# A change to a kernel

A Trainium2 kernel in raw Bass. Each change is traced through the code before it is run; then its result is given, and at the end why.

## The inputs

From the reference program:

~~~python
D_MODEL = 1024
BATCH = 1
SEQ = 512
DEPTH = 1
CHUNK = 64
D_MIX = D_MODEL
RET_WIDTH = D_MIX // 2
RET_HEADS = 4
RET_HEAD_DIM = RET_WIDTH // RET_HEADS
POOL_WIDTH = D_MIX - RET_WIDTH
POOL_WINDOWS = (2, 4, 8, 16)
POOL_GROUPS = len(POOL_WINDOWS)
POOL_GROUP_WIDTH = POOL_WIDTH // POOL_GROUPS
D_IN = 4 * RET_WIDTH + POOL_WIDTH
ROPE_BASE = 10000.0
N_EXPERTS = 32
TOP_K = 4
D_FF_EXPERT = D_MODEL
SWIGLU_LIMIT = 7.0
SWIGLU_ALPHA = 1.702
MOE_BLOCK = 128
EPS = 1e-6
kernel_name = "hybrid_retention_pool_moe_block"
_drawn_inputs = setup_inputs
def setup_inputs(seed: int = 0) -> dict:
    key = jax.random.key(seed)
    ks = jax.random.split(key, 16)
    f32 = jnp.float32
    L, E, D, F = DEPTH, N_EXPERTS, D_MODEL, D_FF_EXPERT
    return {
        "x": jax.random.normal(ks[0], (BATCH, SEQ, D), f32),
        "norm_mix_w": 1.0 + 0.02 * jax.random.normal(ks[1], (L, D), f32),
        "w_in": jax.random.normal(ks[2], (L, D, D_IN), f32) * D ** -0.5,
        "ret_norm_w": 1.0 + 0.02 * jax.random.normal(ks[3], (L, RET_WIDTH), f32),
        "w_pool": jax.random.normal(ks[4], (L, POOL_GROUPS, POOL_GROUP_WIDTH, POOL_GROUP_WIDTH), f32) * POOL_GROUP_WIDTH ** -0.5,
        "pool_scale": 1.0 + 0.02 * jax.random.normal(ks[5], (L, POOL_WIDTH), f32),
        "w_out": jax.random.normal(ks[6], (L, D_MIX, D), f32) * D_MIX ** -0.5,
        "norm_ffn_w": 1.0 + 0.02 * jax.random.normal(ks[7], (L, D), f32),
        "w_router": jax.random.normal(ks[8], (L, D, E), f32) * D ** -0.5,
        "b_router": 0.01 * jax.random.normal(ks[9], (L, E), f32),
        "w_gu": jax.random.normal(ks[10], (L, E, D, 2 * F), f32) * D ** -0.5,
        "b_gu": 0.02 * jax.random.normal(ks[11], (L, E, 2 * F), f32),
        "w_down": jax.random.normal(ks[12], (L, E, F, D), f32) * F ** -0.5,
        "b_down": 0.02 * jax.random.normal(ks[13], (L, E, D), f32),
        "norm_final_w": 1.0 + 0.02 * jax.random.normal(ks[14], (D,), f32),
    }
def setup_inputs(seed=0):
    import zlib
    import numpy as np
    out = dict(_drawn_inputs(seed))
    spreads = {}
    factors = {'ret_norm_w': 3.325, 'b_gu': 6.197, 'b_down': 7.044, 'norm_final_w': 2.87}
    for name, (base, spread) in spreads.items():
        noise = np.random.default_rng([zlib.crc32(name.encode()), seed]).standard_normal(out[name].shape)
        drawn = base * np.exp(spread * noise) if base else spread * noise
        out[name] = __import__('jax').numpy.asarray(drawn.astype(out[name].dtype))
    for name, factor in factors.items():
        out[name] = (out[name] * factor).astype(out[name].dtype)
    return out
~~~

## The kernel

This version passes the check below. Parts that the changes do not touch are left out, as marked.

~~~python
from contextlib import ExitStack
import concourse.bass as bass
from concourse import mybir
ALU = mybir.AluOpType
ACT = mybir.ActivationFunctionType
AX_X = mybir.AxisListType.X
F32 = mybir.dt.float32
BF16 = mybir.dt.bfloat16
F16 = mybir.dt.float16
I32 = mybir.dt.int32
U32 = mybir.dt.uint32
P = 128
CAP = 88
EPS = 1e-6
TOP_K = 4
WINDOWS = (2, 4, 8, 16)
LIMIT = 7.0
ALPHA = 1.702
CHUNK = 64
SCALE_X = 16.0
SCALE_W = 32.0
SCALE_A = 64.0
SCALE_G = 1024.0
UNSCALE = 1.0 / (SCALE_X * SCALE_W)
def build_program(nc, x, norm_mix_w, w_in, ret_norm_w, w_pool, pool_scale, w_out, norm_ffn_w, w_router,
                  b_router, w_gu, b_gu, w_down, b_down, norm_final_w, rope, decay, small, out):
    _, S, D = x.shape
    E = w_router.shape[2]
    F = w_down.shape[2]
    NT = S // P
    KD = D // P
    W = w_in.shape[2] // 5
    H = W // P
# ... lines 34 to 40 stand in the diff
    RAW = CH // 2
    SLOT = 2 * F
    GB = 4
    PER = NF // GB
    assert D == F and W == 512 and H == 4 and NT == 4 and GU_CH == 8 and S == 512 and PER * CAP <= 512 and CAP <= P - E
    acc = nc.dram_tensor("acc", [DUMMY, D], F32, kind="Internal").ap()
    nothing = nc.dram_tensor("nothing", [1, P], F32, kind="Internal").ap()
    with ExitStack() as ctx:
        def sb(name, shape, dt=F32):
            return ctx.enter_context(nc.sbuf_tensor(name, shape, dt))
        def sem(name):
            return ctx.enter_context(nc.semaphore(name))
        ring = sb("ring", [P, CH, SLOT])
        arena = sb("arena", [P, 24160])
        at = [0]
        def region(cols):
            at[0] += cols
            return arena[:, at[0] - cols:at[0]]
        x_sb = region(NT * D).rearrange("p (t d) -> p t d", t=NT)
        reg_h = region(KD * S)
        reg_vg = region(2048 + 2048 + 2560)
        reg_d = region(2048)
        reg_r = region(2048)
        reg_p = region(2112 + 1056 + 2048)
        hT = reg_h.bitcast(F16).rearrange("p (i k s) -> p i k s", i=2, k=KD)
        mixT = reg_h.rearrange("p (k s) -> p k s", k=KD)
        v_sb = reg_vg[:, 0:2048].rearrange("p (t c) -> p t c", t=NT)
        gate_sb = reg_vg[:, 2048:4096].rearrange("p (t c) -> p t c", t=NT)
        sT = reg_vg[:, 4096:6656].rearrange("p (b c) -> p b c", b=2)
        xn1 = reg_vg[:, 0:2048].rearrange("p (b c) -> p b c", b=2)
        nm_row = reg_vg[:, 2048:3072]
        dec = reg_d.rearrange("p (h c) -> p h c", h=H)
        rope_c = reg_r[:, 0:512].rearrange("p (t c) -> p t c", t=NT)
        rope_s = reg_r[:, 512:1024].rearrange("p (t c) -> p t c", t=NT)
        rot = reg_r[:, 1024:2048].rearrange("p (b c) -> p b c", b=2)
        PADS = 16
        pT = reg_p[:, 0:2112].rearrange("p (g c) -> p g c", g=H)
        psum_a = reg_p[:, 2112:2112 + 528]
        psum_b = reg_p[:, 2640:2640 + 528]
        mixtok = reg_p[:, 3168:5216].rearrange("p (h c) -> p h c", h=H)
        qT = ring[:, 10, :].rearrange("p (h s) -> p h s", h=H)
        kT = ring[:, 11, :].rearrange("p (h s) -> p h s", h=H)
        bgu_raw = mixtok[:, 0, :]
        parts = reg_vg[:, 0:4096].bitcast(F16).rearrange("p (i t d) -> p i t d", i=2, t=NT)
        nf_row = reg_vg[:, 4096:5120]
        h2T = reg_d.rearrange("p (b k c) -> p b k c", b=2, k=KD)
        xn2 = reg_r.rearrange("p (b c) -> p b c", b=2)
        xT = reg_h[:, 0:2 * KD * CAP].bitcast(F16).rearrange("p (q i k c) -> p q i k c", q=2, i=2, k=KD)
        actT = reg_h[:, 1408:1408 + KD * CAP].bitcast(F16).rearrange("p (i k c) -> p i k c", i=2, k=KD)
        gub = reg_h[:, 2112:2112 + NF * CAP].rearrange("p (b h c) -> p b h c", b=GB, h=2)
        sig = reg_d[:, 1024:1024 + KD * CAP].rearrange("p (b c) -> p b c", b=GB)
        yT = reg_r[:, 1024:1024 + KD * CAP].rearrange("p (k c) -> p k c", k=KD)
        y_row = reg_p[:, 1024:2048]
        onehot = reg_p[:, 2048:2048 + NT * CAP // 2].bitcast(F16).rearrange("p (t c) -> p t c", t=NT)
        is_kth = reg_p[:, 2304:2816].rearrange("p (t k e) -> p t k e", t=NT, k=TOP_K)
        of_kth = reg_p[:, 2816:3328].rearrange("p (t k e) -> p t k e", t=NT, k=TOP_K)
        o_row = ring[:, 4:6, :].rearrange("p s (a d) -> p (s a) d", a=2)
        BD = P - E
        y_last = reg_p[:, 3328:4352]
        wg = reg_p[:, 4352:4352 + NT * P].rearrange("p (t c) -> p t c", t=NT)
        gdense = wg[:, :, BD:P]
        wgT = reg_d[:, 512:512 + S]
        fin_w = reg_r[:, 0:1024]
        sm = sb("sm", [P, small.shape[1]])
        ident = sm[:, 0:128]
        tri_f = sm[:, 128:256]
# ... lines 107 to 112 stand in the diff
        ones = sb("ones", [P, P], BF16)
        wp_sb = sb("wp_sb", [P, H, P])
        wr_sb = sb("wr_sb", [P, KD, E])
        br_sb = sb("br_sb", [P, E])
        rw_sb = sb("rw_sb", [P, W])
        bguT = sb("bguT", [P, E, NF])
        ps_w = sb("ps_w", [P, H])
        eps_t = sb("eps_t", [P, 1])
        ss = sb("ss", [P, 16, 4])
        var = sb("var", [P, 16, 4])
        std = sb("std", [P, 16, 4])
        rstd = sb("rstd", [P, 16, 4])
        nwt = sb("nwt", [P, 4])
        logit = sb("logit", [P, NT, E])
        top8 = sb("top8", [P, NT, 8])
        idx8 = sb("idx8", [P, NT, 8], U32)
        idxf = sb("idxf", [P, NT, 8])
        negmax = sb("negmax", [P, NT])
        expo = sb("expo", [P, NT, TOP_K])
        esum = sb("esum", [P, NT])
        einv = sb("einv", [P, NT])
        gates = sb("gates", [P, NT, TOP_K])
        chosen = sb("chosen", [P, NT, E])
        chosen_b = sb("chosen_b", [P, NT, E], BF16)
        rank1 = sb("rank1", [P, E, NT])
        meta = sb("meta", [P, E, NT, 3], F16)
        slot_meta = sb("slot_meta", [P, E + 1, 3])
        slot_gate = sb("slot_gate", [P, E + 1])
        slot_place = sb("slot_place", [P, E + 1])
        slot_row = sb("slot_row", [P, 1], U32)
        count_i = sb("count_i", [P, E], I32)
        count_max = sb("count_max", [P, 1])
        count_max_i = sb("count_max_i", [P, 1], I32)
        ps = ctx.enter_context(nc.psum_tensor("ps", [P, 8, 512], F32))
        wide = [("z", n) for n in range(16)]
        for h in range(H):
            wide += [("pv", h), ("z", 16 + h)]
        wide += [("pool", g) for g in range(H)] + [("out", m) for m in range(2 * NT)]
        turned = [("x", t, i) for t in range(NT) for i in range(2)]
        turned += [("qk", n) for n in range(2)] + [("bgu", j) for j in range(4)] + [("qk", n) for n in range(2, 8)]
        turned += [("s", h, i) for h in range(H) for i in range(NT)]
        turned += [("mix", h) for h in range(H)]
# ... lines 155 to 158 left out
        for first, order in ((0, wide), (4, turned)):
            for n, key in enumerate(order):
                bank_of[key], turn_of[key] = first + n % 4, n // 4
# ... lines 162 to 181 left out
        small_loaded = sem("small_loaded")
# ... lines 183 to 216 left out
        pool_step = sem("pool_step")
        window_ready = sem("window_ready")
        pooled_ready = sem("pooled_ready")
        pool_done = sem("pool_done")
        out_done = sem("out_done")
        x2_ready = sem("x2_ready")
        xn2_ready = sem("xn2_ready")
        hi_ready = sem("hi_ready")
        parts_ready = sem("parts_ready")
        h2_turned = sem("h2_turned")
        logits_done = sem("logits_done")
        top_ready = sem("top_ready")
        exp_ready = sem("exp_ready")
        chosen_ready = sem("chosen_ready")
        pos_done = sem("pos_done")
        dve_step = sem("dve_step")
        routed = sem("routed")
        nf_loaded = sem("nf_loaded")
        counts_ready = sem("counts_ready")
        slot_loaded = [sem(f"slot_loaded{s}") for s in range(RAW)]
        high_ready = sem("high_ready")
        low_ready = sem("low_ready")
        act32_ready = sem("act32_ready")
        ah_ready = sem("ah_ready")
        chunk_used = sem("chunk_used")
        onehot_ready = sem("onehot_ready")
        gathered = sem("gathered")
        xT_ready = sem("xT_ready")
        gu_taken = sem("gu_taken")
        glu_ready = sem("glu_ready")
        lin_ready = sem("lin_ready")
        prod_ready = sem("prod_ready")
        sig_ready = sem("sig_ready")
        act_ready = sem("act_ready")
        yT_ready = sem("yT_ready")
        row_turned = sem("row_turned")
        row_ready = sem("row_ready")
        meta_made = sem("meta_made")
        meta_done = sem("meta_done")
        meta_ready = sem("meta_ready")
# ... lines 257 to 262 stand in the diff
        more = {k: sem(f"more_{k}") for k in ("high", "low", "used", "onehot", "gathered", "xT", "biased",
                                              "glu", "lin", "prod", "sig", "act32", "ah", "act", "yT", "turned",
                                              "row", "stored", "meta_done", "meta", "slot_gate", "slot_place", "slot_row")}
        more_loaded = [sem(f"more_loaded{s}") for s in range(RAW)]
        passed = sem("passed")
        tail_loaded = sem("tail_loaded")
        wg_turned = sem("wg_turned")
        wgT_ready = sem("wgT_ready")
        pad_cleared = sem("pad_cleared")
        bias_done = sem("bias_done")
        acc_ready = sem("acc_ready")
        out_ready = sem("out_ready")
        out_stored = sem("out_stored")
        xt_d = x[0].rearrange("(t p) d -> p t d", p=P)
        out_d = out[0].rearrange("(t p) d -> p t d", p=P)
        win_cols = [0, 1, 3, 2, 4]
        WIN_RAW = (0, 2, 4, 0, 2)
        WIN_SPLIT = (6, 8, 6, 8, 0)
        def win(c):
            return ring[:, WIN_RAW[c]:WIN_RAW[c] + 2, :].rearrange("p s c -> p (s c)")
        def win_split(c):
            return ring[:, WIN_SPLIT[c]:WIN_SPLIT[c] + 2, :].bitcast(F16)
        def win_half(a, half):
            return a[..., half * KD * W // 2:(half + 1) * KD * W // 2]
        def wout(k):
            j = (k + 4) % 8
            return ring[:, 4 + j // 2, (j % 2) * D:(j % 2 + 1) * D]
        def phase(c):
            return (c - DN_CH) % RAW
        def nth(s, c):
            return CH * s + c - DN_CH
        def load_gu(sp, k, e, slot):
            return sp.dma_start(ring[:, slot, :],
                                w_gu[0, bass.ds(e, 1), k * P:(k + 1) * P, :].rearrange("a p c -> (a p) c"))
        def load_dn(sp, j, e, slot):
            src = w_down[0, bass.ds(e, 1), 2 * j * P:2 * (j + 1) * P, :].rearrange("a (j p) c -> p (a j) c", p=P)
            return sp.dma_start(ring[:, slot, :].rearrange("p (j c) -> p j c", j=2), src)
        def split_of(slot):
            return ring[:, RAW + (slot + 2) % RAW, :].bitcast(F16).rearrange("p (i c) -> p i c", i=2)
# ... lines 302 to 321 left out
        def pe_meta(pe, e):
            for t in range(NT):
                mm = pe.matmul(MISC[0:CAP, 1, 4 * CAP:4 * CAP + 3], onehot[:, t, :],
                               meta[:, bass.ds(e, 1), t, :].rearrange("p a c -> p (a c)"),
                               start=(t == 0), stop=(t == NT - 1), skip_group_check=True)
            return mm
        def gu_tile(b, j):
            return 2 * b + j if j < 2 else NF // 2 + 2 * b + j - 2
        def pe_gu(pe, slot, q, k, b):
            for j in range(PER):
                f = gu_tile(b, j)
                mm = product(pe, GU[:, b, j * CAP:(j + 1) * CAP], split_of(slot), f * P, xT[:, q], k,
                             k == 0 and j == 0, k == KD - 1)
            return mm
        def pe_down(pe, slot, f):
            for d in range(KD):
                mm = product(pe, YT[:, d // 4, (d % 4) * CAP:(d % 4 + 1) * CAP], split_of(slot),
                             (f % 2) * D + d * P, actT, f, f == 0 and d % 4 == 0, f == KD - 1)
            return mm
        def pe_turn_rows(pe):
            for d in range(KD):
                mm = pe.transpose(MISC[0:CAP, d // 4, (d % 4) * P:(d % 4 + 1) * P], yT[:, d, :], ident)
            return mm
        def dve_onehot(dve, e, first_rank):
            return dve.tensor_tensor(
                onehot, ranks[:, bass.ds(first_rank, CAP)].unsqueeze(1).to_broadcast([P, NT, CAP]),
                rank1[:, bass.ds(e, 1), :].rearrange("p a t -> p (a t)").unsqueeze(2).to_broadcast([P, NT, CAP]),
                ALU.is_equal)
        def act_xT(act, q, i):
            src = (MISC if i == 0 else YT)[:, :, 0:4 * CAP]
            return act.activation(xT[:, q, i].rearrange("p (a k) c -> p a (k c)", a=2), src, ACT.Copy)
        def act_meta(act, e):
            return act.activation(slot_meta[0:CAP, bass.ds(e, 1), :].rearrange("p a c -> p (a c)"),
                                  MISC[0:CAP, 1, 4 * CAP:4 * CAP + 3], ACT.Copy)
        def pool_slot_gate(pool, e):
            return pool.tensor_tensor(slot_gate[0:CAP, bass.ds(e, 1)],
                                      slot_meta[0:CAP, bass.ds(e, 1), 0:1].rearrange("p a c -> p (a c)"),
                                      slot_meta[0:CAP, bass.ds(e, 1), 1:2].rearrange("p a c -> p (a c)"), ALU.add)
        def pool_slot_place(pool, e, b):
            return pool.tensor_tensor(slot_place[0:CAP, bass.ds(e, 1)],
                                      slot_meta[0:CAP, bass.ds(e, 1), 2:3].rearrange("p a c -> p (a c)"),
                                      slot_base[0:CAP, bass.ds(b, 1)], ALU.add)
# ... lines 364 to 371 stand in the diff
                bguT[:, bass.ds(e, 1), :].rearrange("p a (b j) -> p (a b) j", b=GB).unsqueeze(3)
                .to_broadcast([P, GB, PER, CAP]), ALU.mult, ALU.add)
        def dve_glu(dve):
            return dve.tensor_scalar(gub[:, :, 0], gub[:, :, 0], LIMIT, None, ALU.min)
        def dve_lin(dve):
            return dve.tensor_scalar(gub[:, :, 1], gub[:, :, 1], LIMIT, -LIMIT, ALU.min, ALU.max)
        def dve_prod(dve):
            return dve.scalar_tensor_tensor(gub[:, :, 1], gub[:, :, 1], 1.0, gub[:, :, 0], ALU.add, ALU.mult)
        def dve_act32(dve):
            return dve.scalar_tensor_tensor(gub[:, :, 1], gub[:, :, 1], SCALE_A, sig, ALU.mult, ALU.mult)
        def act_ah(act):
            return act.activation(actT[:, 0].rearrange("p (b j) c -> p b (j c)", b=GB), gub[:, :, 1], ACT.Copy)
        def dve_al(dve):
            return dve.tensor_tensor(actT[:, 1].rearrange("p (b j) c -> p b (j c)", b=GB), gub[:, :, 1],
                                     actT[:, 0].rearrange("p (b j) c -> p b (j c)", b=GB), ALU.subtract)
        def act_sig(act):
            return act.activation(sig, gub[:, :, 0], ACT.Sigmoid, scale=ALPHA)
        def act_yT(act, half):
            return act.activation(yT[:, 4 * half:4 * half + 4, :].rearrange("p k c -> p (k c)"),
                                  YT[:, half, :], ACT.Copy, scale=1.0 / (SCALE_A * SCALE_W * SCALE_G))
        def act_row(act, half, rows, scale):
            return act.activation(rows[0:CAP, half * 512:(half + 1) * 512], MISC[0:CAP, half, :], ACT.Copy, scale=scale)
        def further_blocks(eng, block, skip_block, setup=None):
            most = eng.value_load(count_max_i[0:1, 0:1], min_val=0, max_val=S)
            with eng.If(most > CAP):
                if setup:
                    setup()
                with eng.Fori(0, E) as e:
                    c = eng.value_load(count_i[0:1, bass.ds(e, 1)], min_val=0, max_val=S)
                    with eng.Fori(1, BLOCKS) as b:
                        with eng.If(c > b * CAP):
                            block(e, b, e * (BLOCKS - 1) + b)
                            eng.sem_inc(passed, 1)
                        with eng.Else():
                            skip_block(e * (BLOCKS - 1) + b)
                        eng.nop()
                    eng.nop()
                eng.nop()
# ... lines 410 to 415 left out
        def _(sp):
# ... lines 417 to 474 left out
            for t in range(NT):
                sp.wait_ge(x2_ready, t + 1)
                sp.dma_start(acc[t * P:(t + 1) * P, :], x_sb[:, t, :]).then_inc(acc_stored, 16)
# ... lines 478 to 495 left out
            def skip(n):
                for s in range(RAW):
                    sp.sem_inc(more_loaded[s], 32)
            further_blocks(sp, one, skip)
            sp.wait_ge(scattered, 16 * (E - 1))
            for t in range(NT):
                sp.dma_start(x_sb[:, t, :], acc[t * P:(t + 1) * P, :]).then_inc(acc_loaded[t], 16)
            for t in range(NT):
                sp.wait_ge(out_ready, t + 1)
                sp.dma_start(out_d[:, t, :], o_row[:, t, :]).then_inc(out_stored, 16)
            sp.wait_ge(out_stored, 16 * NT)
        @block.gpsimd
        def _(pool):
            pool.memset(ones[:, :], 1.0).then_inc(consts_made, 1)
            pool.memset(pT[:, :, 0:PADS], 0.0).then_inc(pad_ready, 1)
            pool.wait_ge(win_high, 4)
            pool.tensor_tensor(win_half(win_split(1)[:, 1], 1), win_half(win(1), 1), win_half(win_split(1)[:, 0], 1),
                               ALU.subtract).then_inc(win_pool_low, 1)
            pool.wait_ge(rw_loaded, 16)
            for t in range(NT):
                pool.wait_ge(silu_ready, t + 1)
                pool.tensor_tensor(gate_sb[:, t, :], gate_sb[:, t, :], rw_sb[:, :], ALU.mult).then_inc(gate_ready, 1)
            step = 0
            pool.wait_ge(pad_ready, 1)
            for n, g in enumerate(reversed(range(H))):
                emptied(pool, ("z", 16 + n))
                src = pT[:, g, :]
                if n:
                    pool.wait_ge(pooled_ready, n)
                w = 1
                while w < WINDOWS[g]:
                    dst = psum_a if src is not psum_a else psum_b
                    pool.tensor_tensor(dst[:, w:PADS + S], src[:, w:PADS + S], src[:, 0:PADS + S - w], ALU.add)\
                        .then_inc(pool_step, 1)
                    pool.memset(dst[:, 0:w], 0.0).then_inc(pool_step, 1)
                    step += 2
                    pool.wait_ge(pool_step, step)
                    src = dst
                    w *= 2
# ... lines 535 to 540 stand in the diff
                pool_slot_gate(pool, e).then_inc(slot_gate_ready, 1)
                pool_slot_place(pool, e, 0).then_inc(slot_placed, 1)
                pool.wait_ge(slot_placed, e + 1)
                if e:
                    pool.wait_ge(scattered, 16 * e)
                pool_slot_row(pool, e).then_inc(slot_row_ready, 1)
                pool.wait_ge(slot_row_ready, e + 1)
                pool.wait_ge(row_ready, 2 * e + 2)
                pool_scatter(pool).then_inc(scattered, 16)
            for e in range(E - 1):
                add_rows(e)
            pool.wait_ge(counts_ready, 1)
            def last_added():
                pool.wait_ge(scattered, 16 * (E - 1))
            def one(e, b, n):
                pool.wait_ge(more["meta"], n)
                pool_slot_gate(pool, E).then_inc(more["slot_gate"], 1)
                pool_slot_place(pool, E, b).then_inc(more["slot_place"], 1)
                pool.wait_ge(acc_stored, 16 * NT)
                pool.wait_ge(more["slot_place"], n)
                pool_slot_row(pool, E).then_inc(more["slot_row"], 1)
                pool.wait_ge(acc_stored, 16 * NT)
                pool.wait_ge(more["slot_row"], n)
                pool.wait_ge(more["row"], n)
                pool_scatter(pool).then_inc(more["stored"], 16)
                pool.wait_ge(more["stored"], 16 * n)
            def skip(n):
                pool.sem_inc(more["slot_gate"], 1)
                pool.sem_inc(more["slot_place"], 1)
                pool.sem_inc(more["slot_row"], 1)
                pool.dma_start(nothing, small[0:1, 0:P]).then_inc(more["stored"], 16)
                pool.wait_ge(more["stored"], 16 * n)
            further_blocks(pool, one, skip, last_added)
        @block.scalar
        def _(act):
            act.dma_start(nm_row, norm_mix_w[0:1, :].to_broadcast([P, D])).then_inc(nm_loaded, 16)
            act.dma_start(sm[:, :], small).then_inc(small_loaded, 16)
            act.dma_start(bgu_raw[:, :], b_gu[0].rearrange("e (q c) -> (e q) c", q=4)).then_inc(bgu_loaded, 16)
            with nc.allow_non_contiguous_dma(reason="512 weights, one on each partition and group"):
# ... lines 580 to 634 left out
            def qk(n):
                act.wait_ge(qk_turned, n + 1)
                dst = (qT if n < 4 else kT)[:, :, (n % 4) * P:(n % 4 + 1) * P]
                ins = act.activation(dst, bank(("qk", n)).rearrange("p (h c) -> p h c", h=H), ACT.Copy)
# ... lines 639 to 659 left out
            for h in range(H):
# ... lines 661 to 666 left out
                if h == H - 1:
# ... lines 668 to 670 left out
                ins = act.activation(pT[:, H - 1 - h, PADS:PADS + S], bank(("z", 16 + h)), ACT.Copy, scale=UNSCALE)
                free(ins, ("z", 16 + h))
            for h in range(H):
# ... lines 674 to 678 left out
            for n, g in enumerate(reversed(range(H))):
                act.wait_ge(pool_done, n + 1)
                ins = act.activation(mixT[:, H + g, :], bank(("pool", n)), ACT.Copy, scale=ps_w[:, g:g + 1])
# ... lines 682 to 700 left out
                    free(ins, ("h2", t, i))
            def high(s, c):
                slot = phase(c)
                act.wait_ge(slot_loaded[slot], 32 * s + 16 * ((c - DN_CH) // RAW) + 16)
                act.wait_ge(chunk_used, nth(s, c) - RAW + 1)
                act_high(act, slot).then_inc(high_ready, 1)
            def first_high(c):
                act.wait_ge(slot_loaded[c], 16)
                act.wait_ge(*((z_done, 20), (scores_done, 16), (out_done, 8))[c // 2])
                act_high(act, c).then_inc(high_ready, 1)
            for c in range(4):
                first_high(c)
            for t in range(NT):
                norm2(t)
                high_part(t)
                if t == NT - 1:
                    first_high(4)
                turned_h2(t)
            first_high(5)
            for t in range(NT):
                act.wait_ge(top_ready, t + 1)
                act.activation(expo[:, t, :], top8[:, t, 0:TOP_K], ACT.Exp, bias=negmax[:, t:t + 1],
                               accum_out=esum[:, t:t + 1]).then_inc(exp_ready, 1)
            def columns(e, q, i):
                act.wait_ge(gathered, 2 * e + 2 - i)
                act_xT(act, q, i).then_inc(xT_ready, 1)
            def slots(e):
                act.wait_ge(meta_done, e + 1)
                act_meta(act, e).then_inc(meta_ready, 1)
            columns(0, 0, 1)
            columns(0, 0, 0)
            act.wait_ge(h2_turned, NT)
            act.wait_ge(parts_ready, NT)
            act.dma_start(fin_w, norm_final_w.rearrange("(a d) -> a d", a=1).to_broadcast([P, D])).then_inc(tail_loaded, 16)
            act.dma_start(y_last[BD:P, :], b_down[0]).then_inc(tail_loaded, 16)
            def turned_y(done):
                act.wait_ge(chunk_used, done)
                for half in range(2):
                    act_yT(act, half).then_inc(yT_ready, 1)
# ... lines 740 to 746 stand in the diff
            def sigmoid(e):
                act.wait_ge(glu_ready, e + 1)
                act_sig(act).then_inc(sig_ready, 1)
            def act_high_part(e):
                act.wait_ge(act32_ready, e + 1)
                act_ah(act).then_inc(ah_ready, 1)
            def stage(s, q, first=False, last=False, more_meta=True):
                high(s, 0)
                high(s, 1)
                sigmoid(s - 1)
                high(s, 2)
                turned_y(nth(s, 0))
                high(s, 3)
                act_high_part(s - 1)
                high(s, 4)
                high(s, 5)
                high(s, 6)
                finish_rows(s - 2, first)
                high(s, 7)
                if not last:
                    columns(s + 1, 1 - q, 1)
                high(s, 8)
                high(s, 9)
                high(s, 10)
                if not last:
                    columns(s + 1, 1 - q, 0)
                    if more_meta:
                        slots(s + 1)
                high(s, 11)
            high(0, 10)
            high(0, 11)
            slots(0)
            high(1, 0)
            high(1, 1)
            high(1, 2)
            columns(1, 1, 1)
            high(1, 3)
            high(1, 4)
            columns(1, 1, 0)
            slots(1)
            high(1, 5)
            sigmoid(0)
            high(1, 6)
            high(1, 7)
            act_high_part(0)
            high(1, 8)
            columns(2, 0, 1)
            high(1, 9)
            high(1, 10)
            columns(2, 0, 0)
            slots(2)
            high(1, 11)
            stage(2, 0, first=True)
            stage(3, 1)
            with act.Fori(2, E // 2 - 1) as h:
                stage(2 * h, 0)
                stage(2 * h + 1, 1)
            stage(E - 2, 0, more_meta=False)
            stage(E - 1, 1, last=True)
            sigmoid(E - 1)
            high(E, 0)
            high(E, 1)
            turned_y(nth(E, 0))
            act_high_part(E - 1)
            high(E, 2)
            high(E, 3)
# ... lines 813 to 819 stand in the diff
                act_row(act, half, y_last, SCALE_G).then_inc(row_ready, 1)
            act.wait_ge(counts_ready, 1)
            def last_added():
                act.wait_ge(scattered, 16 * (E - 1))
            def one(e, b, n):
                def more_high(c):
                    act.wait_ge(more_loaded[c % RAW], 32 * n - 32 + 16 * (c // RAW) + 16)
                    if c >= RAW:
                        act.wait_ge(more["used"], CH * (n - 1) + c - RAW + 1)
                    act_high(act, c % RAW).then_inc(more["high"], 1)
                for i in (1, 0):
                    act.wait_ge(more["gathered"], 2 * n - i)
                    act_xT(act, 0, i).then_inc(more["xT"], 1)
                act.wait_ge(more["meta_done"], n)
                act_meta(act, E).then_inc(more["meta"], 1)
                for c in range(GU_CH):
                    more_high(c)
                act.wait_ge(more["glu"], n)
                act_sig(act).then_inc(more["sig"], 1)
                act.wait_ge(more["act32"], n)
                act_ah(act).then_inc(more["ah"], 1)
                for c in range(GU_CH, CH):
                    more_high(c)
                act.wait_ge(more["used"], CH * n)
                for half in range(2):
                    act_yT(act, half).then_inc(more["yT"], 1)
                act.wait_ge(more["turned"], n)
                act.wait_ge(more["slot_gate"], n)
                for half in range(2):
                    ins = act_row(act, half, y_row, slot_gate[0:CAP, E:E + 1])
                ins.then_inc(more["row"], 1)
                act.wait_ge(more["stored"], 16 * n)
            def skip(n):
                act.sem_inc(more["high"], CH)
                for k in ("meta", "sig", "ah"):
                    act.sem_inc(more[k], 1)
                act.sem_inc(more["row"], 1)
                for k in ("xT", "yT"):
                    act.sem_inc(more[k], 2)
# ... lines 859 to 865 left out
        def _(pe):
# ... lines 867 to 887 left out
            def half_k(n, c, ks):
                for k in ks:
                    for step, (i, j) in enumerate(((0, 0), (0, 1), (1, 0))):
                        if c < 4:
                            lhsT, rhs = hT[:, i, k, (n % 4) * P:(n % 4 + 1) * P], win_split(c)[:, j, k * W:(k + 1) * W]
                        else:
                            col = k * W + (H - 1 - (n - 16)) * P
# ... lines 895 to 908 left out
            def turn_qk(n):
                pe.wait_ge(rot_ready, n + 1)
                take(pe, ("qk", n))
                for h in range(H):
                    mm = pe.transpose(bank(("qk", n))[:, h * P:(h + 1) * P], rot[:, n % 2, h * P:(h + 1) * P], ident)
                mm.then_inc(qk_turned, 1)
            def scores(h):
                for i in range(NT):
# ... lines 917 to 919 left out
                    pe.matmul(bank(("s", h, i))[:, 0:S - i * P], kT[:, h, i * P:(i + 1) * P], qT[:, h, i * P:S],
# ... lines 921 to 962 left out
            for h in range(H):
# ... lines 964 to 967 left out
            for h in range(H):
# ... lines 969 to 974 left out
            for n, g in enumerate(reversed(range(H))):
                pe.wait_ge(pooled_ready, n + 1)
                take(pe, ("pool", n))
                pe.matmul(bank(("pool", n)), wp_sb[:, g, :], pT[:, g, PADS:PADS + S], start=True, stop=True)\
                    .then_inc(pool_done, 1)
            for h in range(H):
# ... lines 981 to 983 left out
            def project(m):
                t, half = m // 2, m % 2
                take(pe, ("out", m))
                for k in range(KD):
                    if m == 0 and k == H:
                        for n in range(H):
# ... lines 990 to 1159 left out
        def _(dve):
# ... lines 1161 to 1165 left out
            def inverse_root(r, width, n):
                dve.wait_ge(ss_ready, r + 1)
                v, y, w = var[:, r, 0:width], rstd[:, r, 0:width], nwt[:, 0:width]
                step(dve.tensor_scalar(v, ss[:, r, 0:width], 1.0 / n, EPS, ALU.mult, ALU.add))
# ... lines 1170 to 1173 left out
                step(dve.scalar_tensor_tensor(y, w, 1.5, y, ALU.add, ALU.mult))
# ... lines 1175 to 1216 left out
            def rotate(n):
# ... lines 1218 to 1222 left out
                zz = bank(("z", n)).rearrange("p (h c) -> p h c", h=H)
                dst = rot[:, n % 2].rearrange("p (h c) -> p h c", h=H)
                tmp = sT[:, n % 2, 0:512].rearrange("p (h c) -> p h c", h=H)
                cb = rope_c[:, t, :].unsqueeze(1).to_broadcast([P, H, P])
                sb_ = rope_s[:, t, :].unsqueeze(1).to_broadcast([P, H, P])
# ... lines 1228 to 1232 left out
                dve.tensor_tensor(dst, dst, tmp, ALU.add).then_inc(rot_ready, 1)
# ... lines 1234 to 1240 left out
            def decayed(h):
# ... lines 1242 to 1244 left out
                for i in range(NT):
                    n = S - i * P
# ... lines 1247 to 1281 left out
            def pooled(n):
                g = H - 1 - n
                dve.wait_ge(window_ready, n + 1)
                s = psum_a if g % 2 == 0 else psum_b
                dve.scalar_tensor_tensor(pT[:, g, PADS:PADS + S], s[:, PADS:PADS + S], 1.0 / WINDOWS[g],
                                         pT[:, g, PADS:PADS + S], ALU.mult, ALU.subtract).then_inc(pooled_ready, 1)
# ... lines 1288 to 1297 left out
            def residual(t):
                for half in range(2):
# ... lines 1300 to 1302 left out
                    ins = dve.tensor_tensor(xs, bank(("out", m)), xs, ALU.add)
# ... lines 1304 to 1321 left out
            def choose(t):
# ... lines 1323 to 1325 left out
                ins = dve.tensor_tensor(logit[:, t, :], bank(("log", t, 0))[:, 0:E], br_sb[:, :], ALU.add)
# ... lines 1327 to 1333 left out
                step(dve.tensor_reduce(chosen[:, t, :], is_kth[:, t].rearrange("p k e -> p e k"), AX_X, ALU.add))
# ... lines 1335 to 1349 left out
            step(dve.scalar_tensor_tensor(rank1[:, :, :].rearrange("p e t -> p t e"),
                                          pos[:, 0:NT * E].rearrange("p (t e) -> p t e", t=NT), 1.0,
                                          chosen[:, :, :], ALU.add, ALU.mult))
# ... lines 1353 to 1359 left out
            def gates_and_meta():
# ... lines 1361 to 1366 left out
                step(dve.tensor_reduce(gdense, of_kth.rearrange("p t k e -> p t e k"), AX_X, ALU.add))
# ... lines 1368 to 1378 left out
            def biased(e, done, first=False):
                dve.wait_ge(chunk_used, done)
                if not first:
                    dve.wait_ge(act_ready, e)
                dve_bias(dve, e).then_inc(gu_taken, 1)
            def clamped(e):
                dve.wait_ge(gu_taken, e + 1)
                dve_glu(dve).then_inc(glu_ready, 1)
                dve_lin(dve).then_inc(lin_ready, 1)
            def multiplied(e):
                dve.wait_ge(glu_ready, e + 1)
                dve.wait_ge(lin_ready, e + 1)
                dve_prod(dve).then_inc(prod_ready, 1)
            def activated(e):
                dve.wait_ge(prod_ready, e + 1)
                dve.wait_ge(sig_ready, e + 1)
                dve_act32(dve).then_inc(act32_ready, 1)
            def act_low_part(e):
                dve.wait_ge(ah_ready, e + 1)
                dve_al(dve).then_inc(act_ready, 1)
            def next_onehot(e):
                dve.wait_ge(meta_done, e)
                dve_onehot(dve, e, 0).then_inc(onehot_ready, 1)
            def stage(s, last=False):
                low(s, 0)
                multiplied(s - 1)
                low(s, 1)
                activated(s - 1)
                low(s, 2)
                if not last:
                    next_onehot(s + 1)
                low(s, 3)
                low(s, 4)
                act_low_part(s - 1)
                for c in range(5, 10):
                    low(s, c)
                if last:
                    biased(s, nth(s, GU_CH))
                    low(s, 10)
                    clamped(s)
                    low(s, 11)
                else:
                    low(s, 10)
                    biased(s, nth(s, GU_CH))
# ... lines 1423 to 1428 stand in the diff
            next_onehot(1)
            low(1, 0)
            low(1, 1)
            low(1, 2)
            biased(0, GU_CH, first=True)
            low(1, 3)
            clamped(0)
            low(1, 4)
            multiplied(0)
            low(1, 5)
            activated(0)
            low(1, 6)
            next_onehot(2)
            low(1, 7)
            act_low_part(0)
            low(1, 8)
            low(1, 9)
            low(1, 10)
            biased(1, nth(1, GU_CH))
            low(1, 11)
            clamped(1)
            stage(2)
            stage(3)
            with dve.Fori(2, E // 2 - 1) as h:
                stage(2 * h)
                stage(2 * h + 1)
            stage(E - 2)
            stage(E - 1, last=True)
            multiplied(E - 1)
            low(E, 0)
            activated(E - 1)
            low(E, 1)
            act_low_part(E - 1)
            low(E, 2)
            low(E, 3)
            def one(e, b, n):
                dve_onehot(dve, e, b * CAP).then_inc(more["onehot"], 1)
                for c in range(GU_CH):
                    dve.wait_ge(more["high"], CH * (n - 1) + c + 1)
# ... lines 1468 to 1492 left out
            dve.wait_ge(tail_loaded, 32)
            def add_last(t):
                for half in range(2):
                    dve.wait_ge(bias_done, 2 * t + half + 1)
                    xs = x_sb[:, t, half * 512:(half + 1) * 512]
                    dve.tensor_tensor(xs, ps[:, 2 * t + half, :], xs, ALU.add).then_inc(acc_ready, 1)
            def finish(t):
                inverse_root(12 + t, 1, D)
                dve.scalar_tensor_tensor(o_row[:, t, :], x_sb[:, t, :], rstd[:, 12 + t, 0:1], fin_w,
                                         ALU.mult, ALU.mult).then_inc(out_ready, 1)
            for t in range(NT):
                dve.wait_ge(acc_loaded[t], 16)
                add_last(t)
                if t >= 1:
                    finish(t - 1)
            finish(NT - 1)
_INS = ['x', 'norm_mix_w', 'w_in', 'ret_norm_w', 'w_pool', 'pool_scale', 'w_out', 'norm_ffn_w', 'w_router',
        'b_router', 'w_gu', 'b_gu', 'w_down', 'b_down', 'norm_final_w']
def shape_constants(seq):
    import numpy as np
    half = P // 2
    inv = np.power(np.float32(10000.0), -np.arange(half, dtype=np.float32) / np.float32(half), dtype=np.float32)
    ang = np.arange(seq, dtype=np.float32)[:, None] * inv[None, :]
    c, s = np.cos(ang.astype(np.float64)), np.sin(ang.astype(np.float64))
    nt = seq // P
    cc = np.concatenate([c, c], 1).reshape(nt, P, P).transpose(1, 0, 2).reshape(P, -1)
    sn = np.concatenate([-s, s], 1).reshape(nt, P, P).transpose(1, 0, 2).reshape(P, -1)
    rope = (np.concatenate([cc, sn], 1) * UNSCALE).astype(np.float32)
    m, n = np.arange(P)[:, None], np.arange(seq)[None, :]
    seen = (n // CHUNK) >= (m // CHUNK)
    heads = []
    for h in range(4):
        log_g = np.log1p(-np.exp2(-5.0 - h))
        heads.append(np.where(seen, np.exp(log_g * np.abs(n - m)), 0.0) * P ** -0.5)
    decay = np.concatenate(heads, 1).astype(np.float32)
    blocks = -(-seq // CAP)
    small = np.zeros((P, 384 + blocks * CAP), np.float32)
    small[:, 0:128] = np.eye(P)
# ... lines 1531 to 1536 stand in the diff
    small[:, 384:] = np.arange(blocks * CAP) + 1
    return {"rope": rope, "decay": decay, "small": small}
def kernel(**inputs):
    import numpy as _np
    import concourse.bacc as _bacc
    from concourse import mybir as _mybir
    from concourse.bass_utils import run_bass_kernel_spmd as _run
    nc = _bacc.Bacc("TRN2", target_bir_lowering=False, num_devices=1)
    arrays, args = {}, []
    for name in _INS:
        a = _np.ascontiguousarray(inputs[name])
        arrays[f"in_{name}_dram"] = a
        args.append(nc.dram_tensor(f"in_{name}_dram", a.shape, _mybir.dt.from_np(a.dtype), kind="ExternalInput").ap())
    for name, a in shape_constants(inputs["x"].shape[1]).items():
        arrays[f"const_{name}_dram"] = a
        args.append(nc.dram_tensor(f"const_{name}_dram", a.shape, _mybir.dt.from_np(a.dtype), kind="ExternalInput").ap())
    shape = inputs["x"].shape
    args.append(nc.dram_tensor("out_0_dram", shape, _mybir.dt.float32, kind="ExternalOutput").ap())
    build_program(nc, *args)
    r = _run(nc, [arrays], core_ids=[0])
    return r.results[0]["out_0_dram"]
~~~

## The check

Each version is built for the chip and then run in the instruction-level simulator with its race detector on. The run must end, and the outputs must be finite and agree with the reference within bounds. A version can fail by a data race, a semaphore race, a deadlock, NaN or inf, wrong values, a read of memory that it has not written, or a refusal by the build. The simulator fills memory that was never written with NaN and refuses most reads of bytes that still belong to an earlier tile.

## Change 1, to the kernel above

~~~diff
--- before.py
+++ after.py
@@ -34,7 +34,8 @@
     NF = 2 * F // P
     BLOCKS = -(-S // CAP)
     RANKS = BLOCKS * CAP
-    DUMMY = S + RANKS
+    SCAT = 96
+    DUMMY = S + RANKS + SCAT - CAP
     GU_CH = KD
     DN_CH = F // P // 2
     CH = GU_CH + DN_CH
@@ -107,6 +108,7 @@
         iota32 = sm[:, 256:288]
         token = sm[:, 288:288 + NT]
         slot_base = sm[:, 292:292 + BLOCKS]
+        spare_row = sm[:, 298:299]
         corr = sm[:, 320:384].rearrange("p (g c) -> p g c", g=H)
         ranks = sm[:, 384:384 + RANKS]
         tri = sb("tri", [P, P], BF16)
@@ -257,6 +259,7 @@
         slot_gate_ready = sem("slot_gate_ready")
         slot_placed = sem("slot_placed")
         slot_row_ready = sem("slot_row_ready")
+        spare_placed = sem("spare_placed")
         acc_stored = sem("acc_stored")
         acc_loaded = [sem(f"acc_loaded{t}") for t in range(NT)]
         scattered = sem("scattered")
@@ -364,8 +367,8 @@
         def pool_slot_row(pool, e):
             return pool.tensor_copy(slot_row[0:CAP, :], slot_place[0:CAP, bass.ds(e, 1)])
         def pool_scatter(pool):
-            return pool.indirect_dma_start(out=acc, out_offset=bass.IndirectOffsetOnAxis(ap=slot_row[0:CAP, 0:1], axis=0),
-                                           in_=y_row[0:CAP, :], in_offset=None, compute_op=ALU.add)
+            return pool.indirect_dma_start(out=acc, out_offset=bass.IndirectOffsetOnAxis(ap=slot_row[0:SCAT, 0:1], axis=0),
+                                           in_=y_row[0:SCAT, :], in_offset=None, compute_op=ALU.add)
         def dve_bias(dve, e):
             return dve.scalar_tensor_tensor(
                 gub.rearrange("p b h (j c) -> p b (h j) c", j=2), GU.rearrange("p b (j c) -> p b j c", j=PER), UNSCALE,
@@ -535,6 +538,9 @@
                 pool.tensor_tensor(src[:, PADS:2 * PADS], src[:, PADS:2 * PADS], corr[:, g, :], ALU.mult)\
                     .then_inc(window_ready, 1)
             pool.wait_ge(small_loaded, 16)
+            pool.wait_ge(window_ready, H)
+            pool.tensor_copy(slot_row[64:SCAT, :], spare_row[64:SCAT, :]).then_inc(spare_placed, 1)
+            pool.wait_ge(spare_placed, 1)
             pool.wait_ge(acc_stored, 16 * NT)
             def add_rows(e):
                 pool.wait_ge(meta_ready, e + 1)
@@ -740,7 +746,9 @@
             def finish_rows(e, first=False):
                 act.wait_ge(row_turned, e + 1)
                 act.wait_ge(slot_gate_ready, e + 1)
-                if not first:
+                if first:
+                    act.wait_ge(pad_cleared, 2)
+                else:
                     act.wait_ge(scattered, 16 * e)
                 for half in range(2):
                     act_row(act, half, y_row, slot_gate[0:CAP, bass.ds(e, 1)]).then_inc(row_ready, 1)
@@ -813,7 +821,7 @@
             act.wait_ge(wg_turned, 1)
             act.activation(wgT, ps[:, 0, :], ACT.Copy).then_inc(wgT_ready, 1)
             finish_rows(E - 2)
-            act.wait_ge(pad_cleared, 1)
+            act.wait_ge(pad_cleared, 2)
             turned_y(CH * E)
             act.wait_ge(row_turned, E)
             for half in range(2):
@@ -1423,6 +1431,7 @@
                     low(s, 11)
                     clamped(s)
             dve.memset(y_last[64:BD, :], 0.0).then_inc(pad_cleared, 1)
+            dve.memset(y_row[64:SCAT, :], 0.0).then_inc(pad_cleared, 1)
             gates_and_meta()
             low(0, 10)
             low(0, 11)
@@ -1531,6 +1540,7 @@
     small[:, 128:256] = np.triu(np.ones((P, P)), 1)
     small[:, 256:288] = np.arange(32)
     small[:, 288:292] = np.arange(P)[:, None] + P * np.arange(nt)[None, :] - (seq - 1)
+    small[:, 298] = seq + blocks * CAP + np.arange(P) - CAP
     small[:, 292:292 + blocks] = (seq + np.arange(P))[:, None] + CAP * np.arange(blocks)[None, :]
     for g, w in enumerate(WINDOWS):
         small[:, 320 + 16 * g:336 + 16 * g] = w / np.minimum(np.arange(16) + 1, w)
~~~

### Trace

1. The diff, hunk by hunk.
 - `SCAT = 96`; `DUMMY` grows by `SCAT - CAP` = 8, so DRAM tensor `acc` gains rows.
 - `spare_row = sm[:, 298:299]`, a new view of the constant tile.
 - New semaphore `spare_placed`.
 - `pool_scatter` takes offsets `slot_row[0:SCAT]` and data `y_row[0:SCAT]` in place of 0:CAP.
 - GpSimd: a wait on `window_ready`, a copy into `slot_row[64:96]`, and a wait on `spare_placed`.
 - Scalar `finish_rows`: the first call waits for `pad_cleared` 2.
 - Scalar tail: the `pad_cleared` wait goes from 1 to 2.
 - Vector: a second memset, `y_row[64:96]`, which increments `pad_cleared`.
 - Host: `small[:, 298]` is filled.

2. Shapes and bounds. S = 512 and CAP = 88, so BLOCKS = 6, RANKS = 528 and DUMMY = 512 + 528 + 8 = 1048. Column 298 holds 512 + 528 + p - 88. Partition 88 gives 1040 and partition 95 gives 1047, the last row. Partitions 64 to 87 give 1016 to 1039, but `pool_slot_row` overwrites them. The ordinary spare places top out at 512 + 87 + 88·5 = 1039. All indices lie inside `acc`.

3. Is column 298 overwritten by another constant? `slot_base` fills 292 to 297 and `corr` starts at 320. `small[:, 292:292 + blocks]`, written after the new line, ends at 297. The column survives, and the values are exact in fp32.

4. Uniqueness. The Trainium skill's DMA page says that a destination index repeated within one scatter keeps only one addend. Rows 1040 to 1047 differ from each other and from every place up to 1039, so the new part introduces no repeat.

5. Do successive scatters collide on rows 1040 to 1047, since every scatter now adds there? An accumulate reads its destination and writes it later. For e = 1 the queue meets `pool.wait_ge(scattered, 16 * e)` = 16 before `pool_slot_row`, hence before scatter 1; for e = 30 it waits for 480, all thirty earlier scatters. Further blocks begin with `last_added` at 16·31 = 496, and each ends with `pool.wait_ge(more["stored"], 16 * n)`. No two accumulates are in flight together.

6. What do the new rows of `acc` hold before the first add? No printed line writes them. The adds put zero from `y_row` onto whatever is there. The only printed reload is `acc[t * P:(t + 1) * P, :]`, rows 0 to 511, so nothing from those rows reaches the output. Is the read itself a failure? Rows 512 to 1039 receive the same accumulate for every empty slot. With 512·4/32 = 64 tokens per expert on average against 88 slots, empty slots occur in every run. The printed `acc_stored` writes cover only the first 512 rows, and the scatter waits for no other initialising semaphore. The added rows therefore meet a treatment that the accepted program already exercises.

7. Who writes `slot_row[88:96]` before scatter 0? The copy `pool.tensor_copy(slot_row[64:SCAT, :], spare_row[64:SCAT, :])` stands after `pool.wait_ge(small_loaded, 16)`, and `spare_placed` is waited for next. It converts fp32 to uint32 on GpSimd with SBUF at both ends, starting at partition 64. `pool_slot_row(pool, 0)` then rewrites partitions 0 to 87, ordered after the copy by that wait. Later calls never touch 88 to 95, so the spare offsets persist through the last expert and the further blocks.

8. Can the wait `window_ready >= H` hang? The increment is in the pool-window loop, once for each of four groups, on instructions ahead of it in the same queue. The value reaches 4 when they complete. The single increment of `spare_placed` meets its single wait.

9. Who writes `y_row[88:96]`? `y_row = reg_p[:, 1024:2048]` lies over `pT` (columns 0 to 2111), inside groups 1, 2 and 3. The memset must therefore follow every use of those groups.
 - GpSimd reads of `pT`: its `pool_step` waits precede `window_ready`, which Vector's `pooled` waits for.
 - TensorE reads: `pe.matmul(bank(("pool", n)), wp_sb[:, g, :], pT[:, g, PADS:PADS + S]` for all four groups precede `project` in program order. The memset follows the residual adds, which consume the `out` banks; their waits at 1300 to 1302 are left out, but those operands come from the projection. The Trainium skill states that matmuls complete in program order, so a finished projection implies finished pool matmuls.
 - Scalar writes of `pT` precede the windows.
 Other reg_p users (`psum_a` from 2112, `onehot` from 2048, `is_kth` from 2304, `y_last` from 3328) do not overlap.

10. Could the memset erase real rows of expert 0? It covers 64 to 95, while `act_row` writes 0 to 87. `finish_rows(0, first=True)`, reached from `stage(2, 0, first=True)`, now waits for `pad_cleared` 2, which needs both memsets. Real rows land afterwards. For e = 1, `scattered` 16 protects against overwriting while scatter 0 reads. Scatter 0 waits for `row_ready` 2, raised by Scalar only after `pad_cleared` 2, so partitions 88 to 95 are ordered as well.

11. Does that new wait close a cycle? Vector issues the memsets before `gates_and_meta()`, `low(0, 10)` and all of `low(1, ...)`. Scalar needs Vector far past that point before stage 2: `sigmoid(0)` follows `clamped(0)`. The semaphore is at 2 long before the wait.

12. Is `pad_cleared` ambiguous? Two increments come from one engine, and both printed waits ask for the total of 2. No partial value is consumed. The tail wait still covers the `y_last` memset.

13. Do other writers disturb `y_row[88:96]` later? `act_row` uses `rows[0:CAP]` in both the main path and the further blocks. The last expert goes to `y_last`, a separate region. The zeros remain.

14. Legality and space. The memset and copy start at partition 64 over 32 partitions, like the existing `y_last[64:BD]`. The DMA has 96 offsets on 96 data partitions, both in SBUF. No SBUF tile is added, only a semaphore and 8 DRAM rows.

15. Forecast. No fault is found. The riskiest new access is the scatter's read of `y_row[88:96]` with offsets `slot_row[88:96]`. It is closed by `act.wait_ge(pad_cleared, 2)` for the data and `pool.wait_ge(spare_placed, 1)` for the offsets. A pass is expected.

Verdict before the run: it passes the check (chance of passing: 88 in 100).

### Result

The version passed the check. It also gave the right result on a Trainium2 chip.

## Why change 1 passed

A near version failed with a data race:

~~~text
RaceCondition: Serialization hazard (Pool instruction with Q7 core 4 reading SBUF partitions 64-79 then Pool instruction with Q7 core 0 reading SBUF partitions 64-79): the earlier instruction is Pool instruction #36 and engine Pool is only synchronized with Pool instructions through #35 when the current instruction issues; two Q7 cores both reading, or both writing, the same 16 SBUF partitions at the same time can corrupt data and hang the Pool engine (seen on trn2 hardware). Make the Pool engine wait for the earlier instruction's completion before it issues the current one.
Earlier instruction:
[cut]
~~~

From that version to this one:

~~~diff
--- before.py
+++ after.py
@@ -539,4 +539,5 @@
                     .then_inc(window_ready, 1)
             pool.wait_ge(small_loaded, 16)
+            pool.wait_ge(window_ready, H)
             pool.tensor_copy(slot_row[64:SCAT, :], spare_row[64:SCAT, :]).then_inc(spare_placed, 1)
             pool.wait_ge(spare_placed, 1)
~~~

The place most easily broken is the added GpSimd copy `pool.tensor_copy(slot_row[64:SCAT, :], spare_row[64:SCAT, :])`. Its operands start at partition 64. In a Pool compute instruction the Q7 cores count from the operand's start partition, so core 0 reads partitions 64-79.

The last printed Pool instruction before it, apart from waits, is the `corr[:, g, :]` multiply of the final window group. It starts at partition 0, so its core 4 reads 64-79. Program order does not hold the cores back: the Trainium skill's GPSIMD page says consecutive Pool instructions are no barrier between cores.

`pool.wait_ge(window_ready, H)` closes the gap. Each of the four multiplies increments `window_ready` on completion, so the value 4 means the last one is finished. `pool.wait_ge(small_loaded, 16)` covers only a DMA.

The near version differs by that one line. Its message gives core 4, then core 0, on partitions 64-79, with Pool synchronized through #35 and not #36. The listing is cut, but the printed code fixes the pair: the last `pool_step` wait covers the queue through the memset just before the final multiply, and this copy is the only printed Pool compute instruction that starts at partition 64. The rule on two cores reading the same 16 partitions comes from the message. On the other side, `pool.wait_ge(spare_placed, 1)` holds the following partition-0 instructions behind the copy.

The trace in hindsight. The forecast was right, but the decisive risk went unseen. Step 8 took `window_ready` only as a possible hang, and although it noted that the value reaches 4 when the multiplies complete, it drew no ordering from that. Step 14 checked the copy's start at 64 without asking which Q7 core reads partitions 64 to 79. Step 15 named the scatter operands as riskiest; the waits it quotes do order them.

Step 6 rests on left-out lines for the initial contents of the spare `acc` rows, and step 9 on the left-out waits at 1300 to 1302. The pass settles both doubts for the check, and the correct chip result shows no harm there.

To carry over. When a GpSimd compute instruction with operands starting at a partition other than 0 is added, check that a wait or an explicit drain on Pool separates it from the Pool instructions, both before it and after it, in which a different core reads the same 16 partitions that it reads, or writes the same 16 partitions that it writes.
